# A change to a kernel

A Trainium2 kernel in raw Bass. Each change is traced through the code before it is run; then its result is given, and at the end why.

## The inputs

From the reference program:

~~~python
D_MODEL = 1024
BATCH = 1
SEQ = 256
DEPTH = 1
HEAD_DIM = 64
DIL_GROUPS = ((128, 1), (512, 4), (2048, 16))
A_HEADS_PER_GROUP = 4
A_HEADS = A_HEADS_PER_GROUP * len(DIL_GROUPS)
A_OUT = A_HEADS_PER_GROUP * HEAD_DIM
B_HEADS = 4
B_V_DIM = 2 * HEAD_DIM
B_OUT = B_HEADS * B_V_DIM
C_HEADS = 4
C_OUT = C_HEADS * HEAD_DIM
IDX_HEADS = 8
IDX_DIM = 64
TOPK_MAX = 256
D_FF = 2816
NUM_BUCKETS = 32
MAX_DISTANCE = 2048
BIAS_HEADS = A_HEADS + B_HEADS + C_HEADS
Q_BLOCK = 128
RMS_EPS = 1e-6
A_QKV_COLS = 3 * A_HEADS * HEAD_DIM
B_QK_COLS = 4 * B_HEADS * HEAD_DIM
B_V_COLS = B_HEADS * B_V_DIM
C_COLS = C_HEADS * HEAD_DIM + 2 * HEAD_DIM
IDX_COLS = IDX_HEADS * IDX_DIM + IDX_DIM + IDX_HEADS
GATE_COLS = 3 * D_MODEL
N_IN = A_QKV_COLS + B_QK_COLS + B_V_COLS + C_COLS + IDX_COLS + GATE_COLS
CTX_LEN = 256
GRID_W = 64
HY_WIDTH = 512
HY_BANDS = 16
HY_EMB = 2 * HY_BANDS + 1
HY_FILTER_ORDER = 64
HY_DECAY_TARGET = 1e-2
HY_DECAY_SHORT = 0.3
HY_DECAY_LONG = 1.5
def setup_inputs(seed=0):
    out = dict(first_inputs(seed))
    for name, value in second_inputs(seed + 1).items():
        if name != "x":
            out[name + "_2"] = value
    return out
def setup_inputs(seed=0):
    import zlib
    import numpy as np
    out = dict(_drawn_inputs(seed))
    spreads = {}
    factors = {'diff_lambda': 3.464,
     'hy_conv_b_2': 3.187,
     'hy_ffn_b1_2': 4.201,
     'hy_ffn_b2_2': 2.736,
     'hy_freq_2': 7.518,
     'rw_ln_b_2': 7.163}
    for name, (base, spread) in spreads.items():
        noise = np.random.default_rng([zlib.crc32(name.encode()), seed]).standard_normal(out[name].shape)
        drawn = base * np.exp(spread * noise) if base else spread * noise
        out[name] = jnp.asarray(drawn.astype(out[name].dtype))
    for name, factor in factors.items():
        out[name] = (out[name] * factor).astype(out[name].dtype)
    return out
~~~

## The kernel

This version passes the check below. Parts that the changes do not touch are left out, as marked.

~~~python
import math
from contextlib import ExitStack
import concourse.bass as bass
import numpy as np
from concourse import mybir
P = 128
T = 256
TT = T // P
D = 1024
KC = D // P
D_FF = 2816
FC = D_FF // P
# ... lines 13 to 20 left out
EPS = 1e-6
# ... lines 22 to 28 left out
NE, CAP, D_EXP = 16, 32, 2048
# ... lines 30 to 34 left out
AX_X = mybir.AxisListType.X
# ... lines 36 to 41 left out
        self.src, self.first = [], {}
    def mark(self, name):
        self.first[name] = len(self.src)
# ... lines 45 to 68 left out
        self.nc, self.ctx, self.phase, self.made = nc, ctx, phase, {}
# ... lines 70 to 80 left out
        self.eng, self.sem, self.n = eng, sem, 0
# ... lines 82 to 93 left out
    st = g.stream
# ... lines 95 to 99 left out
        dst = g.ring[:, i % R, 0:n]
# ... lines 101 to 112 left out
def split_hi(nc, g, act, i):
    s, n = i, g.stream.src[i][0]
    wait_tile(g, act, i)
    if s >= H:
        act.wait_ge(g.split_used, s - H + 1)
    nc.scalar.copy(g.whi[:, s % H, 0:n], g.ring[:, i % R, 0:n]).then_inc(g.hi_done, 1)
def split_lo(nc, g, dve, i):
    s, n = i, g.stream.src[i][0]
    dve.wait_ge(g.hi_done, s + 1)
    nc.vector.tensor_tensor(g.wlo[:, s % H, 0:n], g.ring[:, i % R, 0:n], g.whi[:, s % H, 0:n].bitcast(F32),
                            ALU.subtract).then_inc(g.tiles_split, 1)
def split_pair(g, pe, i, k):
    s, n = i, g.stream.src[i][0]
    pe.wait_ge(g.tiles_split, s + 1)
    return [w[:, s % H, 0:n].rearrange("p (k n) -> p k n", k=k) for w in (g.whi, g.wlo)]
def wait_used(g, eng, i):
    eng.wait_ge(g.split_used, i + 1)
# ... lines 130 to 136 left out
def product3(nc, out, lhs, rhs, start, stop, shared=False):
    nc.tensor.matmul(out, lhs[0], rhs[0], start=start, stop=False, skip_group_check=shared)
    nc.tensor.matmul(out, lhs[0], rhs[1], start=False, stop=False, skip_group_check=shared)
    return nc.tensor.matmul(out, lhs[1], rhs[0], start=False, stop=stop, skip_group_check=shared)
def rms_transposed(g, nc, S, src, dst, gain, shift):
    xn, ss, ps = g.xn, g.ss, g.ps
# ... lines 143 to 149 left out
        nc.vector.tensor_scalar(ss[:, 2:4], ss[:, 0:2], 1.0 / D, EPS, ALU.mult, ALU.add).then_inc(S["mean"], 1)
# ... lines 151 to 153 left out
            nc.vector.tensor_scalar(xn[:, t], src[:, t], ss[:, 4 + t:5 + t], None, ALU.mult).then_inc(S["normed"], 1)
# ... lines 155 to 181 left out
        self.nc, self.g, self.S, self.src, self.xn, self.j = nc, g, S, src, xn, j
# ... lines 183 to 201 left out
        t, half = q // 2, q % 2
# ... lines 203 to 207 left out
        t, half = q // 2, q % 2
# ... lines 209 to 229 left out
        self.nc, self.g, self.S, self.src, self.gain, self.pair, self.first = nc, g, S, src, gain, pair, first
    def quarter(self, q, k):
        t, half = self.order[q]
        kk = 4 * half + k
# ... lines 234 to 236 left out
        for q, (t, half) in enumerate(self.order):
# ... lines 238 to 244 left out
        nc, g, S = self.nc, self.g, self.S
# ... lines 246 to 258 left out
        nc, g, S = self.nc, self.g, self.S
# ... lines 260 to 268 left out
        nc.vector.tensor_scalar(g.ss[:, 2:4], g.ss[:, 0:2], 1.0 / D, EPS, ALU.mult, ALU.add).then_inc(S["mean"], 1)
# ... lines 270 to 273 left out
        S = Sems(nc, ctx, "setup")
# ... lines 275 to 280 left out
        block = ctx.enter_context(nc.Block(no_gpsimd_drain=True))
# ... lines 282 to 307 left out
        def _(sp):
            load_tiles(g, sp, R)
            sp.dma_start(buckets[:, 0:BIAS_HEADS], I["rel_bias"]).then_inc(S["buckets"], 16)
            sp.dma_start(buckets[:, BIAS_HEADS:], I["k_onehot"]).then_inc(S["buckets"], 16)
            sp.dma_start(dmask[:], I["k_dmask"]).then_inc(S["buckets"], 16)
            sp.dma_start(lamv[:, 0:256], I["diff_lambda"].rearrange("l a b -> l (a b)").to_broadcast([P, 256])
                         ).then_inc(S["lam"], 16)
            sp.wait_ge(S["dbias"], 1)
            sp.dma_start(g.bias_dram, dbias[:]).then_inc(S["stored"], 16)
            sp.wait_ge(S["stored"], 16)
        @block.tensor
        def _(pe):
            pe.wait_ge(S["rows"], n_rows[0])
            nc.tensor.transpose(g.ps[:, 0, 0:NA], rows[0:NA, 0, :], g.ident[0:NA, 0:NA])
            nc.tensor.transpose(g.ps[:, 1, 0:NB], rows[0:NB, 1, :], g.ident[0:NB, 0:NB]).then_inc(S["cols"], 1)
            pe.wait_ge(S["buckets"], 48)
            nc.tensor.matmul(g.ps[0:BIAS_HEADS, 2, 0:DIST], buckets[:, 0:BIAS_HEADS], buckets[:, BIAS_HEADS:],
                             start=True, stop=True).then_inc(S["bias_ps"], 1)
# ... lines 326 to 345 left out
        S = Sems(nc, ctx, name)
        side = beside(S, ctx, name) if beside else None
        late = [ctx.enter_context(nc.sbuf_tensor(f"{name}_late_{part}", [P, LATE, T], F32R)) for part in ("hi", "lo")]
        early = [ctx.enter_context(nc.sbuf_tensor(f"{name}_hid_{part}", [P, FC - LATE, T], F32R)) for part in ("hi", "lo")]
        silu = ctx.enter_context(nc.sbuf_tensor(f"{name}_silu", [P, 2, 2 * T], F32))
        tmp = ctx.enter_context(nc.sbuf_tensor(f"{name}_tmp", [P, 2 * T], F32))
        split_buffers(nc, ctx, g, name)
        xt, ps = g.xt2, g.ps
        first = g.stream.first[name]
# ... lines 355 to 359 left out
        block = ctx.enter_context(nc.Block(no_gpsimd_drain=True))
# ... lines 361 to 368 left out
        def _(sp):
            if side:
                side.start_loads(sp)
                for k in range(2 * pairs):
                    load_tiles(g, sp, first + k + R + 1)
                    side.load(sp, k)
                side.load_context(sp)
            load_tiles(g, sp, down0 + pairs + R)
            if side:
                side.store(sp)
# ... lines 379 to 497 left out
        S = Sems(nc, ctx, "mix")
        def sb(name, shape):
            return ctx.enter_context(nc.sbuf_tensor(name, shape, F32))
        pr = sb("proj", [P, TT, N_IN])
        ps = g.ps
# ... lines 503 to 511 left out
            def _(sp):
                load_tiles(g, sp, in0 + n_in + R)
            @block.tensor
            def _(pe):
                entry.pe(pe)
                for k in range(n_in):
                    if k >= 4:
                        pe.wait_ge(S1["copied"], k - 3)
                    column_product(nc, g, pe, in0 + k, ps[:, k % 4, :], entry if k == 0 else None)
# ... lines 521 to 525 left out
            def _(act):
                entry.act(act)
                act.wait_ge(S1["rstd"], 1)
                def copy(k):
                    wait_used(g, act, in0 + k)
                    dst, src = copy_out(k)
                    for t in range(TT):
                        ins = nc.scalar.activation(dst[:, t], src[:, t], ACT.Copy, scale=g.ss[:, 6 + t:7 + t])
                    ins.then_inc(S1["copied"], 1)
                with_splits(lambda i: split_hi(nc, g, act, i) if i >= in0 + 2 else None, tiles, copy)
            @block.vector
            def _(dve):
                entry.dve(dve)
                for i in tiles[2:]:
                    split_lo(nc, g, dve, i)
# ... lines 541 to 544 left out
        S = Sems(nc, ctx, "att")
        def sb(name, shape):
            return ctx.enter_context(nc.sbuf_tensor(name, shape, F32))
        ps = g.ps
# ... lines 549 to 559 left out
            def _(sp):
                skew = bass.AP(tensor=g.bias_dram.tensor, offset=0, ap=[[1, P], [DIST, BIAS_HEADS], [1, T]])
                sp.dma_start(g.bias[:], skew).then_inc(S1["skewed"], 16)
                sp.dma_start(flip[:], g.I["k_flip"]).then_inc(S1["skewed"], 16)
# ... lines 564 to 594 left out
            def _(pool):
                pool.wait_ge(S1["inverse"], 1)
                for n in (1, 3, 5):
                    nc.gpsimd.tensor_tensor(*scaled(n), ALU.mult).then_inc(S1["unit1"], 1)
# ... lines 599 to 607 left out
                    nc.vector.tensor_reduce(hs[:, t, h0:h0 + heads], s3, AX_X, ALU.add).then_inc(S1["summed"], 1)
                dve.wait_ge(S1["summed"], len(parts))
                nc.vector.tensor_scalar(hs[:, :, 0:45], hs[:, :, 0:45], 1.0 / HD, EPS, ALU.mult, ALU.add).then_inc(S1["mean"], 1)
# ... lines 611 to 662 left out
        S = Sems(nc, ctx, "idx")
        def sb(name, shape):
            return ctx.enter_context(nc.sbuf_tensor(name, shape, F32))
        relu = sb("relu", [P, 2, 2, T])
        wix = sb("wix", [P, TT, IDX_HEADS])
        ps = g.ps
        block = ctx.enter_context(nc.Block(no_gpsimd_drain=True))
# ... lines 670 to 682 left out
        def _(act):
            for i, (t, m) in enumerate(pairs):
                nk = causal_keys(t)[0]
                act.wait_ge(S["raw"], i + 1)
                if i >= 2:
                    act.wait_ge(S["added"], 2 * (i - 1))
                b = 2 * (i % 2)
                nc.scalar.activation(relu[:, i % 2, :, 0:nk], ps[:, b:b + 2, 0:nk], ACT.Relu, scale=HD ** -0.5).then_inc(S["relu"], 1)
# ... lines 691 to 713 left out
        ch(nc.vector.match_replace(out=wk, in_to_replace=top[:], in_values=src, imm_value=-3e38))
# ... lines 715 to 731 left out
        S = Sems(nc, ctx, "sm")
        def sb(name, shape):
            return ctx.enter_context(nc.sbuf_tensor(name, shape, F32))
        lg = sb("logits", [P, 2, 4, T])
        pt = sb("probs_t", [P, 2, 8, P])
        st = sb("stats", [P, 2, 16])
        rden = sb("rden", [P, 4, 4])
        ps, o = g.ps, g.o
        top, cnt = sb("top", [P, 8]), sb("cnt", [P, 4])
        work, sel = pr[:, 0, T:2 * T], pr[:, 0, 2 * T:5 * T].rearrange("p (k n) -> p k n", k=3)
        steps = [(u, h0 + h, t) for u in "ab" for h0 in (0, 2) for t in range(TT) for h in range(2)] + [("c", 0, t) for t in range(TT)]
        block = ctx.enter_context(nc.Block(no_gpsimd_drain=True))
# ... lines 744 to 925 left out
def column_product(nc, g, pe, i, bank, entry=None):
# ... lines 927 to 942 left out
def turn_rows(nc, g, pe, S, src, dst_name, n, bank0=0):
    q = 0
    for t in range(TT):
        for half in range(n // 4):
# ... lines 947 to 953 left out
def turned_place(g, dst, q, n, bank0=0):
    t, half = q // (n // 4), q % (n // 4)
    return (dst[:, 4 * half:4 * half + 4, P * t:P * t + P],
            g.ps[:, bank0 + q % 2, :].rearrange("p (k n) -> p k n", k=4))
def turned_hi(nc, g, act, S, pair, dst_name, n, bank0=0):
    for q in range(TT * n // 4):
        act.wait_ge(S[dst_name + "_turned"], q + 1)
        nc.scalar.copy(*turned_place(g, pair[0], q, n, bank0)).then_inc(S[dst_name + "_hi"], 1)
def turned_lo(nc, g, dve, S, pair, dst_name, n, bank0=0):
    for q in range(TT * n // 4):
        dve.wait_ge(S[dst_name + "_hi"], q + 1)
        lo, src = turned_place(g, pair[1], q, n, bank0)
        hi = turned_place(g, pair[0], q, n, bank0)[0]
        nc.vector.tensor_tensor(lo, src, hi.bitcast(F32), ALU.subtract).then_inc(S[dst_name], 1)
def mixer_out(nc, g, pr):
    with ExitStack() as ctx:
        S = Sems(nc, ctx, "mo")
        def sb(name, shape):
            return ctx.enter_context(nc.sbuf_tensor(name, shape, F32))
        ps, o = g.ps, g.o
        split_buffers(nc, ctx, g, "mixout")
        y, tmp, sq = pr[:, :, 0:D], pr[:, :, D:2 * D], pr[:, :, 2 * D:2 * D + 512]
        st = sb("st", [P, TT, 8])
        dnorm = col(g, "diff_out_norm")
        br0 = g.stream.first["w_branch_a"]
        out0 = g.stream.first["w_out"]
        a, c, b0, b1 = range(br0, br0 + 4)
        block = ctx.enter_context(nc.Block(no_gpsimd_drain=True))
# ... lines 982 to 991 left out
        def summed(bank, t):
            return ps[:, bank + 2 * t:bank + 2 * t + 2, :].rearrange("p b n -> p (b n)")
        @block.sync
        def _(sp):
            load_tiles(g, sp, out0 + 4 + R)
        @block.scalar
        def _(act):
            def hi_o(q):
                act.wait_ge(S["ot_turned"], q + 1)
                dst, from_ = turned_o(0, q)
# ... lines 1002 to 1005 left out
            def gates(branch):
# ... lines 1007 to 1036 left out
        def _(pool):
            for t in range(TT):
                pool.wait_ge(S["gated"], 3 + t)
                nc.gpsimd.tensor_tensor(y[:, t], y[:, t], tmp[:, t], ALU.add).then_inc(S["y_ac"], 1)
        @block.vector
        def _(dve):
            ch = Chain(dve, S["dve"])
            v = nc.vector
            def lo_o(q):
                dve.wait_ge(S["ot_hi"], q + 1)
                dst, from_ = turned_o(1, q)
                hi = turned_o(0, q)[0].bitcast(F32)
# ... lines 1049 to 1059 left out
            def lo_y(q):
                dve.wait_ge(S["yt_hi"], q + 1)
                dst, from_ = turned_y(1, q)
                v.tensor_tensor(dst, from_, turned_y(0, q)[0].bitcast(F32), ALU.subtract).then_inc(S["yt"], 1)
# ... lines 1064 to 1068 left out
            v.tensor_scalar(st[:, :, 0:4], st[:, :, 0:4], 1.0 / P, EPS, ALU.mult, ALU.add).then_inc(S["mean"], 1)
# ... lines 1070 to 1081 left out
            for t in range(TT):
                gate("c", t, tmp[:, t], 0).then_inc(S["gated"], 1)
            split_lo(nc, g, dve, b1)
            def add_b(t):
                dve.wait_ge(S["y_ac"], t + 1)
                ch(gate("b", t, tmp[:, t], 4))
                v.tensor_tensor(y[:, t], y[:, t], tmp[:, t], ALU.add).then_inc(S["y"], 1)
# ... lines 1089 to 1098 left out
            for t in range(TT):
                if t:
                    wait_used(g, dve, out0 + 3)
# ... lines 1102 to 1106 left out
        def _(pe):
            def turn(src, t, chunks, bank, turned):
                for n, k in enumerate(chunks):
                    mm = nc.tensor.transpose(ps[:, bank, P * n:P * n + P], src[:, t, P * k:P * k + P], g.ident[:])
                mm.then_inc(S[turned], 1)
# ... lines 1112 to 1122 left out
            part(a, 1, 0, 4, True, True).then_inc(g.split_used, 1)
# ... lines 1124 to 1128 left out
            part(c, 1, 6, 0, True, True).then_inc(g.split_used, 1)
# ... lines 1130 to 1133 left out
            part(b0, 1, 2, 4, True, False).then_inc(g.split_used, 1)
# ... lines 1135 to 1137 left out
            part(b1, 1, 4, 4, False, True).then_inc(g.split_used, 1)
# ... lines 1139 to 1141 left out
            for half in range(2):
                turn(y, 1, range(4 * half, 4 * half + 4), 2 + half, "yt_turned")
            part(out0 + 1, 0, 2, 4, False, False)
            pe.wait_ge(S["yt"], 3)
            part(out0, 1, 0, 4, True, False).then_inc(g.split_used, 1)
            part(out0 + 1, 1, 2, 4, False, False).then_inc(g.split_used, 1)
            pe.wait_ge(S["yt"], 4)
            part(out0 + 2, 0, 4, 4, False, False)
            part(out0 + 3, 0, 6, 4, False, True).then_inc(S["first_summed"], 1)
            part(out0 + 2, 1, 4, 4, False, False).then_inc(g.split_used, 1)
            part(out0 + 3, 1, 6, 4, False, True).then_inc(g.split_used, 1)
def token_product(nc, g, pe, lhs, i0, n_tiles, k0=0):
    for m in range(n_tiles):
        w = split_pair(g, pe, i0 + m, 2)
        for c in range(2):
            k = 2 * m + c
            for t in range(TT):
                for n in range(2):
# ... lines 1160 to 1165 stand in the diff
    g.ps = ctx.enter_context(nc.psum_tensor("ps", [P, 8, 512], F32))
    g.ring = sb("ring", [P, R, WT])
    g.ident, g.va, g.vb = sb("ident", [P, P]), sb("va", [P, NA]), sb("vb", [P, NB])
    g.ones = sb("ones", [P, T])
    g.lam, g.ss = sb("lam", [P, 1]), sb("ss", [P, 8])
    g.x, g.xquarter = sb("x", [P, TT, D]), sb("xquarter", [P, 4, P])
    g.xt2 = [ctx.enter_context(nc.sbuf_tensor(f"xt_{part}", [P, KC, T], F32R)) for part in ("hi", "lo")]
    g.tile_loaded = [ctx.enter_context(nc.semaphore(f"tile_loaded_{i}")) for i in range(R)]
    g.hi_done, g.tiles_split, g.split_used = (
        ctx.enter_context(nc.semaphore(n)) for n in ("hi_done", "tiles_split", "split_used"))
# ... lines 1176 to 1190 left out
def first_block(nc, g, I, ctx, dump=None):
    with ExitStack() as mine:
        def sb(name, shape):
            return mine.enter_context(nc.sbuf_tensor(name, shape, F32))
        g.o, g.bias = sb("o", [P, TT, D]), sb("bias", [P, BIAS_HEADS, T])
        g.xn = g.o
# ... lines 1197 to 1204 left out
def constants():
    ident = np.eye(P, dtype=np.float32)
# ... lines 1207 to 1224 left out
CH = 32
NCH = T // CH
PAIRS = 4
# ... lines 1228 to 1231 left out
TPE = 3 * KC
ER = 16
EXPERTS_PER_TURN = 2
# ... lines 1235 to 1249 left out
class Modulation:
    steps = {k: 2 if k in (2, 5, 8, 11, 14) else 1 for k in range(2, 21)}
    TAPS, NORM, LAST, SPEC = 6, 12, 13, 14
    def __init__(self, nc, g, I, S, ctx, name):
        def sb(nm, shape, scope=ctx):
            return scope.enter_context(nc.sbuf_tensor(f"{name}_{nm}", shape, F32))
        self.nc, self.g, self.I, self.S, self.ps = nc, g, I, S, g.ps
# ... lines 1257 to 1262 left out
        self.csil, self.rows, self.sel = sb("csil", [P, KC, 32]), sb("mod_rows", [P, 2, 256]), sb("mod_sel", [P, 2])
        self.post, self.slot = sb("post", [P, 2, KC]), sb("mod_tile", [P, WT])
        self.post_rows = sb("post_rows", [2 * KC, P])
        self.cx = self.slot[:].rearrange("p (t n) -> p t n", t=TT)
        self.normed = Normed(nc, g, S, self.cx, g.xn, 1)
# ... lines 1268 to 1275 left out
        I, S = self.I, self.S
        sp.dma_start(self.sel[:], I["k_modsel"]).then_inc(S["sel"], 16)
        for dst, src in ((self.feat[:], I["k_feat"]), (self.w1[:], I["hy_ffn_w1_2"][0]), (self.w2[:], I["hy_ffn_w2_2"][0]),
                         (self.w3[:], I["hy_ffn_w3_2"][0])):
            sp.dma_start(dst, src).then_inc(S["ffn_in"], 16)
        for dst, src in ((self.fz[:], I["k_fz"].rearrange("(t p) n -> p t n", p=P)),
                         (self.decay[:], I["k_decay"].rearrange("(t p) n -> p t n", p=P))):
# ... lines 1283 to 1298 left out
        S = self.S
# ... lines 1300 to 1303 left out
        S, ps, mm_, fz = self.S, self.ps, self.nc.tensor.matmul, self.fz
# ... lines 1305 to 1395 left out
        S, nc, g = self.S, self.nc, self.g
# ... lines 1397 to 1400 left out
        S, nc = self.S, self.nc
# ... lines 1402 to 1421 left out
        S, tt = self.S, self.nc.gpsimd.tensor_tensor
        ch = Chain(pool, S["pool"])
# ... lines 1424 to 1431 left out
        S, g, ps, v, arg, k2 = self.S, self.g, self.ps, self.nc.vector, self.arg, self.k2
# ... lines 1433 to 1466 left out
        S, g, v = self.S, self.g, self.nc.vector
# ... lines 1468 to 1473 left out
            v.tensor_tensor(self.post[:, j], m3[:, KC * m:KC * m + KC, 0], col(g, name, 0, KC), ALU.mult).then_inc(S["post"], 1)
# ... lines 1475 to 1481 left out
def feature_product(g, nc, pe, S, i0, n_chunks, x, banks=4, after={}):
# ... lines 1483 to 1502 left out
def mix_neighbours(v, ch, dst, src, own, prev, nxt, add=None):
# ... lines 1504 to 1514 left out
    def __init__(self, nc, g, I, S, sb, keys, banks, squares=None):
        self.nc, self.g, self.I, self.S, self.keys, self.banks = nc, g, I, S, keys, banks
# ... lines 1517 to 1554 left out
        kk = self.g.kk[:].rearrange("p c t -> p (c t)")
# ... lines 1556 to 1559 left out
        S = Sems(nc, ctx, "ctx")
        def sb(name, shape):
            return ctx.enter_context(nc.sbuf_tensor(name, shape, F32))
        raw = sb("ctx_raw", [P, 9, T])
        normed = Normed(nc, g, S, g.x, g.xn, 0)
# ... lines 1565 to 1570 left out
        def _(sp):
            units.load(sp)
            load_tiles(g, sp, i0 + 5)
            load_lora(g, sp, I, 0)
            load_tiles(g, sp, i0 + 5 + R)
        @block.tensor
        def _(pe):
            feature_product(g, nc, pe, S, i0, 9, g.xt2, after={7: units.pe_sums, 8: units.pe_back})
        @block.gpsimd
        def _(pool):
            normed.pool(pool)
            pool.wait_ge(S["keys_mixed"], PAIRS)
            units.pool(pool)
# ... lines 1584 to 1628 left out
        def sb(name, shape):
            return ctx.enter_context(nc.sbuf_tensor("pj_" + name, shape, F32))
# ... lines 1631 to 1642 left out
        def _(sp):
            for dst, src in ((fz[:], I["k_fz"].rearrange("(t p) n -> p t n", p=P)), (gi[:], I["k_gi"].rearrange("(k p) n -> p k n", p=P)),
                             (alt[:], I["k_alt"])):
                sp.dma_start(dst, src).then_inc(S["consts"], 16)
            units.load(sp)
            load_lora(g, sp, I, 0)
            load_tiles(g, sp, i0 + nf // 2 + R)
# ... lines 1650 to 1652 left out
            def turn(pe):
                pe.wait_ge(S["z"], 1)
                for t in range(TT):
                    for c in range(4):
                        mm = nc.tensor.transpose(ps[:, 4 + t, P * c:P * c + P], zh[:, 4 + c, P * t:P * t + P], g.ident[:])
                mm.then_inc(S["zturn"], 1)
# ... lines 1659 to 1686 left out
        def _(pool):
            pool.wait_ge(S["mixed"], 8)
            nc.gpsimd.tensor_tensor(zh[:, 4:8], zh[:, 4:8], zh[:, 8:12], ALU.mult).then_inc(S["z"], 1)
            pool.wait_ge(S["mixed"], 16)
            units.pool(pool)
# ... lines 1692 to 1764 left out
        def sb(n, shape):
            return ctx.enter_context(nc.sbuf_tensor(f"{name}_{n}", shape, F32))
# ... lines 1767 to 1780 left out
        def sb(nm, shape):
            return ctx.enter_context(nc.sbuf_tensor(f"{name}i_{nm}", shape, F32))
# ... lines 1783 to 1801 left out
            def _(sp):
                sp.wait_ge(S["lora"], 1)
                load_lora(g, sp, I, 1)
# ... lines 1805 to 1919 left out
        def sb(nm, shape):
            return ctx.enter_context(nc.sbuf_tensor(f"{name}c_{nm}", shape, F32))
# ... lines 1922 to 2168 left out
class States:
# ... lines 2170 to 2174 left out
    def pe_step(self, pe, n):
# ... lines 2176 to 2178 left out
        if n < self.moves:
            for par in range(2):
                lo = HD * par
# ... lines 2182 to 2194 left out
        for pr in range(PAIRS):
            for par in range(2):
                lo = HD * par
# ... lines 2198 to 2223 left out
def recurrence_states(nc, g, store, part, st, ctx_only, name, d):
    with ExitStack() as ctx:
        S = Sems(nc, ctx, name + "s")
        states = States(nc, g, S, store, part, st, ctx_only, d)
        normed = Normed(nc, g, S, g.x, g.xn, 0) if ctx_only else None
        block = ctx.enter_context(nc.Block(no_gpsimd_drain=True))
        @block.tensor
        def _(pe):
            for n in range(NCH):
                states.pe_step(pe, n)
                if normed and n < 4:
                    normed.pe(pe, n)
        if normed:
            @block.scalar
            def _(act):
                for q in range(4):
                    normed.act_hi(act, q)
# ... lines 2241 to 2251 left out
def merge_phase(nc, g, I, z, yh, store):
    with ExitStack() as ctx:
        S = Sems(nc, ctx, "mg")
        def sb(name, shape):
            return ctx.enter_context(nc.sbuf_tensor("mg_" + name, shape, F32))
        gates, post = sb("gates", [P, TT, 2 * D]), sb("post", [P, D])
        lng, lnb, gup = sb("lng", [P, RW_WIDTH]), sb("lnb", [P, RW_WIDTH]), sb("gup", [P, RW_WIDTH])
        hsel = sb("hsel", [P, 2])
        slg, q = sb("slg", [P, T]), sb("q", [P, PAIRS, T])
# ... lines 2261 to 2263 left out
        mixed, tmp = sb("mixed", [P, TT, D]), sb("tmp", [P, TT, D])
        ss = sb("ss", [P, 8])
        y, vt = store["y"], store["v"]
        ps, v = g.ps, nc.vector
        i0, hy0, rw0, out0 = (g.stream.first[n] for n in ("w_gates", "hy_proj", "rw_proj", "w_out_2"))
# ... lines 2269 to 2271 left out
        def branch_rows(part, t):
            return (g.xt2[part][:, PAIRS:2 * PAIRS, P * t:P * t + P], ps[:, 1 + t, :].rearrange("p (c n) -> p c n", c=PAIRS))
        @block.sync
        def _(sp):
            for dst, src in ((lng[:], I["rw_ln_g_2"].to_broadcast([P, RW_WIDTH])), (lnb[:], I["rw_ln_b_2"].to_broadcast([P, RW_WIDTH])),
# ... lines 2277 to 2285 stand in the diff
                column_product(nc, g, pe, i0 + i, ps[:, i % 2, :])
            pe.wait_ge(S["consts"], 80)
            pe.wait_ge(S["slg"], 1)
            pe.wait_ge(S["q"], 1)
            pe.wait_ge(S["gates"], 8)
            for t in range(TT):
                mm_(ps[:, 2 + t, :], slg[:, P * t:P * t + P], gup[:], start=True, stop=True)
# ... lines 2293 to 2296 left out
            token_product(nc, g, pe, g.xt2, hy0, 2)
            pe.wait_ge(S["yrw"], 1)
            for t in range(TT):
                for c in range(PAIRS):
# ... lines 2301 to 2321 stand in the diff
                if k >= 2:
                    gate(k - 2)
            nc.scalar.copy(g.xt2[0][:, 0:4], yh[:]).then_inc(S["yh_hi"], 1)
            for i in (hy0 + 2, hy0 + 3, hy0 + 4):
                split_hi(nc, g, act, i)
# ... lines 2327 to 2342 stand in the diff
            for i in range(3):
                split_lo(nc, g, dve, i0 + i)
            for c in range(PAIRS):
                ch(v.scalar_tensor_tensor(q[:, c], z[:, c], col(g, "rw_r_k_2", c), store["kmod"][:, c], ALU.mult, ALU.mult))
            v.memset(ss[:, 6:8], 0.0).then_inc(S["q"], 1)
            ch(v.tensor_reduce(st[:, :, 0], heads(y), AX_X, ALU.add))
            ch(v.tensor_scalar(st[:, :, 0], st[:, :, 0], 1.0 / HD, None, ALU.mult))
            for t in range(TT):
                m3 = st[:, t, 0].unsqueeze(2).to_broadcast([P, RW_HEADS, HD])
                ch(v.tensor_tensor(cen[:, t].rearrange("p (h e) -> p h e", e=HD), y[:, t].rearrange("p (h e) -> p h e", e=HD), m3, ALU.subtract))
            ch(v.tensor_tensor(sq, cen[:], cen[:], ALU.mult))
            ch(v.tensor_reduce(st[:, :, 1], heads(sq), AX_X, ALU.add))
            v.tensor_scalar(st[:, :, 1], st[:, :, 1], 1.0 / HD, LN_EPS, ALU.mult, ALU.add).then_inc(S["var"], 1)
            for i in (3, 4):
                split_lo(nc, g, dve, i0 + i)
            dve.wait_ge(S["root"], 1)
            ch(v.reciprocal(st[:, :, 2], st[:, :, 2]))
# ... lines 2360 to 2365 left out
            for i in range(5, 10):
                split_lo(nc, g, dve, i0 + i)
            dve.wait_ge(S["yh_hi"], 1)
            v.tensor_tensor(g.xt2[1][:, 0:4], yh[:], g.xt2[0][:, 0:4].bitcast(F32), ALU.subtract).then_inc(S["yh"], 1)
            split_lo(nc, g, dve, hy0 + 2)
# ... lines 2371 to 2374 left out
                ch(v.tensor_tensor(y3, vt[:, t].rearrange("p (h e) -> p h e", e=HD), st[:, t, 3].unsqueeze(2).to_broadcast([P, RW_HEADS, HD]), ALU.mult))
                ch(v.tensor_tensor(y[:, t], y[:, t], cen[:, t], ALU.add))
                ins = v.tensor_tensor(y[:, t], y[:, t], ps[:, 2 + t, :], ALU.mult)
                ins.then_inc(S["yrw"], 1) if t else ch(ins)
# ... lines 2379 to 2408 stand in the diff
def load_expert_tile(nc, g, sp, I, e, j, n):
    slot = expert_slot(g, n)
    if j < 2 * KC:
        w = I[("exp_w1_2", "exp_w3_2")[j // KC]][0].rearrange("e (k p) f -> p (e k) f", p=P)
# ... lines 2413 to 2418 left out
def router_phase(nc, g, I, xet, mt, aff):
    with ExitStack() as ctx:
        S = Sems(nc, ctx, "rt")
        def sb(name, shape):
            return ctx.enter_context(nc.sbuf_tensor("rt_" + name, shape, F32))
# ... lines 2424 to 2432 stand in the diff
            sp.dma_start(rw[:], I["router_w_2"][0].rearrange("(k p) e -> p k e", p=P)).then_inc(S["consts"], 16)
            sp.dma_start(iota[:], I["k_iota"]).then_inc(S["consts"], 16)
            for j in range(ER):
# ... lines 2436 to 2494 stand in the diff
        S = Sems(nc, ctx, "ex")
        def sb(name, shape):
            return ctx.enter_context(nc.sbuf_tensor("ex_" + name, shape, F32))
        xe = sb("xe", [P, KC, CAP])
        silu, hid, ht = sb("silu", [P, 512]), sb("hid", [P, 512]), sb("ht", [P, 4, P])
        wsel, wselt = sb("wsel", [P, TT, 4, CAP]), sb("wselt", [P, T])
        iota, ye, zero = sb("iota", [P, CAP]), sb("ye", [P, 512]), sb("zero", [P, 512])
        ss, post, tmp = sb("ss", [P, 8]), sb("post", [P, D]), sb("tmp", [P, TT, D])
# ... lines 2503 to 2505 left out
        turn = EXPERTS_PER_TURN * TPE
        def loaded(ee, n):
            return ee * (16 * turn // ER) + 16 * (n // ER + 1)
        @block.sync
        def _(sp):
            sp.dma_start(iota[:], I["k_iota"]).then_inc(S["consts"], 16)
            sp.dma_start(post[:], g.post_dram[0:1, 1].to_broadcast([P, D])).then_inc(S["consts"], 16)
# ... lines 2513 to 2515 left out
            with sp.Fori(1, NE // EXPERTS_PER_TURN) as ee:
                for n in range(turn):
                    sp.wait_ge(used, ee * turn + (n - ER + 1))
# ... lines 2519 to 2570 left out
        def _(act):
            with act.Fori(0, NE) as e:
# ... lines 2573 to 2575 left out
                nc.scalar.copy(wselt[:], ps[:, 6, 0:T]).then_inc(S["wselt"], 1)
                act.wait_ge(S["hturn"], e + 1)
                nc.scalar.copy(ht[:], ps[:, 6, :].rearrange("p (c q) -> p c q", c=4)).then_inc(S["ht"], 1)
                act.wait_ge(used, e * TPE + TPE)
                nc.scalar.copy(ye[:], ps[:, 7, :]).then_inc(S["ye"], 1)
            act.wait_ge(S["added"], NE)
            for t in range(TT):
                nc.scalar.activation(tmp[:, t].rearrange("p (b n) -> p b n", b=2), ps[:, 2 * t:2 * t + 2, :], ACT.Square,
                                     accum_out=ss[:, t:t + 1]).then_inc(S["ss"], 1)
            act.wait_ge(S["mean"], 1)
            nc.scalar.activation(ss[:, 4:6], ss[:, 2:4], ACT.Sqrt).then_inc(S["root"], 1)
        @block.vector
        def _(dve):
# ... lines 2589 to 2591 left out
            def prepare(e, static):
                one = (lambda x, i, n: x[:, :, i:i + n]) if static else (lambda x, i, n: x[:, :, bass.ds(i, n)])
                v.tensor_copy(xe[:], one(xet, e * CAP, CAP)).then_inc(S["xe"], 1)
# ... lines 2595 to 2614 left out
            for t in range(TT):
                bank = ps[:, 2 * t:2 * t + 2, :].rearrange("p b n -> p (b n)")
                ch(v.scalar_tensor_tensor(tmp[:, t], bank, ss[:, 4 + t:5 + t], post[:], ALU.mult, ALU.mult))
                v.tensor_tensor(g.x[:, t], g.x[:, t], tmp[:, t], ALU.add).then_inc(S["done"], 1)
def second_block(nc, g, I, out_dram, dump=None):
    with ExitStack() as ctx:
        def sb(name, shape):
            return ctx.enter_context(nc.sbuf_tensor(name, shape, F32))
        g.mod, g.scale, g.shift, g.own = sb("mod", [P, 96]), sb("scale", [P, 3, KC]), sb("shift", [P, 3, KC]), sb("own", [P, RWC])
        with ExitStack() as rec:
            def sr(name, shape):
                return rec.enter_context(nc.sbuf_tensor(name, shape, F32))
# ... lines 2627 to 2630 left out
            with ExitStack() as c1:
                g.xn = c1.enter_context(nc.sbuf_tensor("xn", [P, TT, D], F32))
# ... lines 2633 to 2643 left out
            with ExitStack() as c1:
                g.xn = c1.enter_context(nc.sbuf_tensor("xn_lat", [P, TT, D], F32))
# ... lines 2646 to 2656 left out
        xet, mt, aff = sb("xet", [P, KC, NE * CAP]), sb("mt", [P, TT, NE]), sb("aff", [P, TT, NE])
        with ExitStack() as c1:
            g.xn = c1.enter_context(nc.sbuf_tensor("xn_moe", [P, TT, D], F32))
            router_phase(nc, g, I, xet, mt, aff)
        expert_phase(nc, g, I, xet, mt, aff, out_dram)
def constants_2():
    f32 = np.float32
    sel = np.zeros((P, 2), f32)
# ... lines 2665 to 2736 left out
~~~

## The check

Each version is built for the chip and then run in the instruction-level simulator with its race detector on. The run must end, and the outputs must be finite and agree with the reference within bounds. A version can fail by a data race, a semaphore race, a deadlock, NaN or inf, wrong values, a read of memory that it has not written, or a refusal by the build. The simulator fills memory that was never written with NaN and refuses most reads of bytes that still belong to an earlier tile. The race detector takes semaphore waits and drains, with what follows from them, as order. Queue order serves between TensorE's matmuls and transposes, except in the row-tile case below; on another engine it does not order a compute instruction's write after an earlier compute instruction's read, whatever the distance. It also counts as data races, when nothing orders them, two engines on one PSUM bank and 32-partition quadrant, reads included; two matmuls from different row tiles of one tiling mode into one bank and quadrant; and two Pool instructions in which different Q7 cores both read or both write the same 16 partitions, the cores being counted from each operand's start partition. A wait on an engine's compute instruction covers its earlier compute instructions. Most reads of SBUF or PSUM bytes last written under another tensor's name are refused, padding included.

## Change 1, to the kernel above

~~~diff
--- before.py
+++ after.py
@@ -1160,6 +1160,13 @@
                     mm = product3(nc, g.ps[:, 4 + 2 * t + n, :], [x[:, k0 + k, P * t:P * t + P] for x in lhs],
                                   [x[:, c, 512 * n:512 * n + 512] for x in w], k == 0, k == 2 * n_tiles - 1)
         mm.then_inc(g.split_used, 1)
+def tile_product(nc, g, pe, lhs, i, t, k, first, last):
+    w = split_pair(g, pe, i, 2)
+    for c in range(2):
+        for n in range(2):
+            mm = product3(nc, g.ps[:, 4 + 2 * t + n, :], [x[:, k + c, P * t:P * t + P] for x in lhs],
+                          [x[:, c, 512 * n:512 * n + 512] for x in w], first and c == 0, last and c == 1)
+    return mm
 def allocate(nc, ctx, g):
     def sb(name, shape):
         return ctx.enter_context(nc.sbuf_tensor(name, shape, F32))
@@ -2277,9 +2284,25 @@
                              (gup[:], I["rw_g_up_2"][0]), (hsel[:], I["k_headsel"]), (post[:], g.post_dram[0:1, 0].to_broadcast([P, D]))):
                 sp.dma_start(dst, src).then_inc(S["consts"], 16)
             load_tiles(g, sp, out0 + 4 + R)
+        def turned_mixed(part, q):
+            return (g.xt2[part][:, 4 * (q % 2):4 * (q % 2) + 4, P * (q // 2):P * (q // 2) + P],
+                    ps[:, q, :].rearrange("p (k n) -> p k n", k=4))
+        def summed(t):
+            return ps[:, 4 + 2 * t:6 + 2 * t, :].rearrange("p b n -> p (b n)")
+        def wait_sum(eng, t, last, n):
+            if t:
+                wait_used(g, eng, last)
+            else:
+                eng.wait_ge(S["first_tile"], n)
         @block.tensor
         def _(pe):
             mm_ = nc.tensor.matmul
+            def turn(t):
+                for half in range(2):
+                    for k in range(4):
+                        kk = 4 * half + k
+                        mm = nc.tensor.transpose(ps[:, 2 * t + half, P * k:P * k + P], mixed[:, t, P * kk:P * kk + P], g.ident[:])
+                    mm.then_inc(S["mt_turned"], 1)
             for i in range(8):
                 if i >= 2:
                     pe.wait_ge(S["gates"], i - 1)
@@ -2301,21 +2324,38 @@
                     mm = nc.tensor.transpose(ps[:, 1 + t, P * c:P * c + P], y[:, t, P * c:P * c + P], g.ident[:])
             mm.then_inc(S["yturn"], 1)
             pe.wait_ge(S["yt"], 2)
-            pe.wait_ge(S["hy_read"], 2)
-            token_product(nc, g, pe, g.xt2, rw0, 2, PAIRS)
-            pe.wait_ge(S["mixed"], TT)
-            turn_rows(nc, g, pe, S, mixed, "mt", KC)
+            for t in range(TT):
+                pe.wait_ge(S["hy_read"], t + 1)
+                mm = tile_product(nc, g, pe, g.xt2, rw0, t, PAIRS, True, False)
+                if t:
+                    mm.then_inc(g.split_used, 1)
+                    pe.wait_ge(S["mixed"], 1)
+                    turn(0)
+                mm = tile_product(nc, g, pe, g.xt2, rw0 + 1, t, PAIRS + 2, False, True)
+                mm.then_inc(g.split_used, 1) if t else mm.then_inc(S["first_tile"], 1)
+            pe.wait_ge(S["mt"], 1)
+            tile_product(nc, g, pe, g.xt2, out0, 0, 0, True, False)
+            pe.wait_ge(S["mixed"], 2)
+            turn(1)
+            tile_product(nc, g, pe, g.xt2, out0 + 1, 0, 2, False, False)
+            pe.wait_ge(S["mt"], 3)
+            tile_product(nc, g, pe, g.xt2, out0, 1, 0, True, False).then_inc(g.split_used, 1)
+            tile_product(nc, g, pe, g.xt2, out0 + 1, 1, 2, False, False).then_inc(g.split_used, 1)
             pe.wait_ge(S["mt"], 4)
-            token_product(nc, g, pe, g.xt2, out0, 4)
+            tile_product(nc, g, pe, g.xt2, out0 + 2, 0, 4, False, False)
+            tile_product(nc, g, pe, g.xt2, out0 + 3, 0, 6, False, True).then_inc(S["first_tile"], 1)
+            tile_product(nc, g, pe, g.xt2, out0 + 2, 1, 4, False, False).then_inc(g.split_used, 1)
+            tile_product(nc, g, pe, g.xt2, out0 + 3, 1, 6, False, True).then_inc(g.split_used, 1)
         @block.scalar
         def _(act):
-            nc.scalar.activation(slg[:], z[:, 13, :], ACT.Sigmoid).then_inc(S["slg"], 1)
             def gate(i):
                 wait_used(g, act, i0 + i)
                 nc.scalar.activation(gates[:, :, 256 * i:256 * i + 256],
                                      ps[:, i % 2, :].rearrange("p (t n) -> p t n", t=TT), ACT.Sigmoid).then_inc(S["gates"], 1)
             for k in range(10):
                 split_hi(nc, g, act, i0 + k)
+                if k == 1:
+                    nc.scalar.activation(slg[:], z[:, 13, :], ACT.Sigmoid).then_inc(S["slg"], 1)
                 if k == 4:
                     act.wait_ge(S["var"], 1)
                     nc.scalar.activation(st[:, :, 2], st[:, :, 1], ACT.Sqrt).then_inc(S["root"], 1)
@@ -2327,16 +2367,23 @@
             act.wait_ge(S["yturn"], 1)
             for t in range(TT):
                 nc.scalar.copy(*branch_rows(0, t)).then_inc(S["yt_hi"], 1)
-            for i in (out0 + 1, out0 + 2):
+            split_hi(nc, g, act, out0 + 1)
+            def hi(q):
+                act.wait_ge(S["mt_turned"], q + 1)
+                nc.scalar.copy(*turned_mixed(0, q)).then_inc(S["mt_hi"], 1)
+            for q in range(4):
+                hi(q)
+            for i in (out0 + 2, out0 + 3):
                 split_hi(nc, g, act, i)
-            turned_hi(nc, g, act, S, g.xt2, "mt", KC)
-            split_hi(nc, g, act, out0 + 3)
-            wait_used(g, act, out0 + 3)
-            for t in range(TT):
-                nc.scalar.activation(tmp[:, t].rearrange("p (b n) -> p b n", b=2), ps[:, 4 + 2 * t:6 + 2 * t, :], ACT.Square,
-                                     accum_out=ss[:, t:t + 1]).then_inc(S["ss"], 1)
-            act.wait_ge(S["mean"], 1)
-            nc.scalar.activation(ss[:, 4:6], ss[:, 2:4], ACT.Sqrt).then_inc(S["root2"], 1)
+            for t in range(TT):
+                wait_sum(act, t, out0 + 3, 2)
+                nc.scalar.activation(tmp[:, t], summed(t), ACT.Square, accum_out=ss[:, t:t + 1]).then_inc(S["ss"], 1)
+                act.wait_ge(S["mean"], t + 1)
+                nc.scalar.activation(ss[:, 4 + t:5 + t], ss[:, 2 + t:3 + t], ACT.Sqrt).then_inc(S["root2"], 1)
+                act.wait_ge(S["x"], t + 1)
+                nc.scalar.activation(tmp[:, t], g.x[:, t], ACT.Square, accum_out=g.ss[:, t:t + 1]).then_inc(S["next_ss"], 1)
+                act.wait_ge(S["next_mean"], t + 1)
+                nc.scalar.activation(g.ss[:, 4 + t:5 + t], g.ss[:, 2 + t:3 + t], ACT.Sqrt).then_inc(S["next_root"], 1)
         @block.vector
         def _(dve):
             ch = Chain(dve, S["dve"])
@@ -2379,30 +2426,41 @@
             split_lo(nc, g, dve, hy0 + 3)
             wait_used(g, dve, hy0 + 1)
             for t in range(TT):
-                bank = ps[:, 4 + 2 * t:6 + 2 * t, :].rearrange("p b n -> p (b n)")
-                v.tensor_tensor(mixed[:, t], bank, gates[:, t, 0:D], ALU.mult).then_inc(S["hy_read"], 1)
+                v.tensor_tensor(mixed[:, t], summed(t), gates[:, t, 0:D], ALU.mult).then_inc(S["hy_read"], 1)
             for t in range(TT):
                 dve.wait_ge(S["yt_hi"], t + 1)
                 lo, src = branch_rows(1, t)
                 v.tensor_tensor(lo, src, branch_rows(0, t)[0].bitcast(F32), ALU.subtract).then_inc(S["yt"], 1)
+            def mix(t):
+                wait_sum(dve, t, rw0 + 1, 1)
+                ch(v.tensor_tensor(tmp[:, t], summed(t), gates[:, t, D:2 * D], ALU.mult))
+                v.tensor_tensor(mixed[:, t], mixed[:, t], tmp[:, t], ALU.add).then_inc(S["mixed"], 1)
+            def lo(q):
+                dve.wait_ge(S["mt_hi"], q + 1)
+                dst, from_ = turned_mixed(1, q)
+                v.tensor_tensor(dst, from_, turned_mixed(0, q)[0].bitcast(F32), ALU.subtract).then_inc(S["mt"], 1)
+            mix(0)
             split_lo(nc, g, dve, out0)
-            wait_used(g, dve, rw0 + 1)
-            for t in range(TT):
-                bank = ps[:, 4 + 2 * t:6 + 2 * t, :].rearrange("p b n -> p (b n)")
-                ch(v.tensor_tensor(tmp[:, t], bank, gates[:, t, D:2 * D], ALU.mult))
-                v.tensor_tensor(mixed[:, t], mixed[:, t], tmp[:, t], ALU.add).then_inc(S["mixed"], 1)
-            for i in (out0 + 1, out0 + 2):
+            lo(0)
+            lo(1)
+            mix(1)
+            split_lo(nc, g, dve, out0 + 1)
+            lo(2)
+            lo(3)
+            for i in (out0 + 2, out0 + 3):
                 split_lo(nc, g, dve, i)
-            turned_lo(nc, g, dve, S, g.xt2, "mt", KC)
-            split_lo(nc, g, dve, out0 + 3)
-            dve.wait_ge(S["ss"], TT)
-            v.tensor_scalar(ss[:, 2:4], ss[:, 0:2], 1.0 / D, EPS, ALU.mult, ALU.add).then_inc(S["mean"], 1)
-            dve.wait_ge(S["root2"], 1)
-            ch(v.reciprocal(ss[:, 4:6], ss[:, 4:6]))
-            for t in range(TT):
-                bank = ps[:, 4 + 2 * t:6 + 2 * t, :].rearrange("p b n -> p (b n)")
-                ch(v.scalar_tensor_tensor(tmp[:, t], bank, ss[:, 4 + t:5 + t], post[:], ALU.mult, ALU.mult))
-                ch(v.tensor_tensor(g.x[:, t], g.x[:, t], tmp[:, t], ALU.add))
+            for t in range(TT):
+                one = slice(t, t + 1)
+                dve.wait_ge(S["ss"], t + 1)
+                v.tensor_scalar(ss[:, 2 + t:3 + t], ss[:, one], 1.0 / D, EPS, ALU.mult, ALU.add).then_inc(S["mean"], 1)
+                dve.wait_ge(S["root2"], t + 1)
+                ch(v.reciprocal(ss[:, 4 + t:5 + t], ss[:, 4 + t:5 + t]))
+                ch(v.scalar_tensor_tensor(tmp[:, t], summed(t), ss[:, 4 + t:5 + t], post[:], ALU.mult, ALU.mult))
+                v.tensor_tensor(g.x[:, t], g.x[:, t], tmp[:, t], ALU.add).then_inc(S["x"], 1)
+                dve.wait_ge(S["next_ss"], t + 1)
+                v.tensor_scalar(g.ss[:, 2 + t:3 + t], g.ss[:, one], 1.0 / D, EPS, ALU.mult, ALU.add).then_inc(S["next_mean"], 1)
+                dve.wait_ge(S["next_root"], t + 1)
+                ch(v.reciprocal(g.ss[:, 6 + t:7 + t], g.ss[:, 4 + t:5 + t]))
 def expert_slot(g, n):
     i = n % ER
     return g.ring[:, i, :] if i < R else g.ex_ring[:, i - R, :]
@@ -2424,9 +2482,12 @@
         rw, iota = sb("w", [P, KC, NE]), sb("iota", [P, CAP])
         st, at = sb("st", [P, TT, 4]), sb("at", [NE, T])
         work, top, cnt, sel = sb("work", [NE, T]), sb("top", [NE, 8]), sb("cnt", [NE, 4]), sb("sel", [NE, 3, T])
-        pick, xt = sb("pick", [P, TT, NE, CAP]), sb("xt", [P, KC, T])
+        with ExitStack() as early:
+            xt = early.enter_context(nc.sbuf_tensor("rt_xt", [P, KC, T], F32))
+        xn_lo, xn_hi = (ctx.enter_context(nc.sbuf_tensor(f"rt_xn_{part}", [P, TT, D], F32R)) for part in ("lo", "hi"))
+        pick = ctx.enter_context(nc.sbuf_tensor("rt_pick", [P, TT, NE, CAP], F32R))
         ps, v = g.ps, nc.vector
-        act_n, dve_n, pe_n = rms_transposed(g, nc, S, g.x, xt, g.scale[:, 2, :], g.shift[:, 2, :])
+        gain, shift = g.scale[:, 2, :], g.shift[:, 2, :]
         block = ctx.enter_context(nc.Block(no_gpsimd_drain=True))
         @block.sync
         def _(sp):
@@ -2436,59 +2497,87 @@
                 load_expert_tile(nc, g, sp, I, 0, j, j)
         @block.tensor
         def _(pe):
-            pe_n(pe)
+            for t in range(TT):
+                pe.wait_ge(S["normed"], t + 1)
+                for k in range(KC):
+                    mm = nc.tensor.transpose(ps[:, k // 2, T * (k % 2) + P * t:T * (k % 2) + P * t + P], g.xn[:, t, P * k:P * k + P], g.ident[:])
+            mm.then_inc(S["turned"], 1)
+            pe.wait_ge(S["xt_early"], 2)
+            pe.wait_ge(S["xt_late"], 2)
             pe.wait_ge(S["consts"], 32)
             for t in range(TT):
                 for k in range(KC):
-                    mm = nc.tensor.matmul(ps[:, 2, NE * t:NE * t + NE], xt[:, k, P * t:P * t + P], rw[:, k], start=k == 0, stop=k == KC - 1)
+                    mm = nc.tensor.matmul(ps[:, 4, NE * t:NE * t + NE], xt[:, k, P * t:P * t + P], rw[:, k], start=k == 0, stop=k == KC - 1)
             mm.then_inc(S["logits"], 1)
             pe.wait_ge(S["aff"], 1)
             for t in range(TT):
-                mm = nc.tensor.transpose(ps[0:NE, 3, P * t:P * t + P], aff[:, t], g.ident[:])
+                mm = nc.tensor.transpose(ps[0:NE, 5, P * t:P * t + P], aff[:, t], g.ident[:])
             mm.then_inc(S["afft"], 1)
             pe.wait_ge(S["slots"], 1)
             for t in range(TT):
-                mm = nc.tensor.transpose(ps[:, 4, NE * t:NE * t + NE], sel[:, 0, P * t:P * t + P], g.ident[0:NE, 0:NE])
+                mm = nc.tensor.transpose(ps[:, 6, NE * t:NE * t + NE], sel[:, 0, P * t:P * t + P], g.ident[0:NE, 0:NE])
             mm.then_inc(S["slott"], 1)
             pe.wait_ge(S["pick"], TT)
+            pe.wait_ge(S["xn_lo"], TT)
             for k in range(KC):
-                if k >= 2:
-                    pe.wait_ge(S["xet"], k - 1)
+                if k >= 4:
+                    pe.wait_ge(S["xet"], k - 3)
                 for t in range(TT):
-                    mm = nc.tensor.matmul(ps[:, 5 + k % 2, :], g.xn[:, t, P * k:P * k + P], pick[:, t].rearrange("p e s -> p (e s)"),
-                                          start=t == 0, stop=t == TT - 1)
+                    for n, x in enumerate((xn_hi, xn_lo)):
+                        mm = nc.tensor.matmul(ps[:, k % 4, :], x[:, t, P * k:P * k + P], pick[:, t].rearrange("p e s -> p (e s)"),
+                                              start=t == 0 and n == 0, stop=t == TT - 1 and n == 1)
                 mm.then_inc(S["gathered"], 1)
         @block.scalar
         def _(act):
-            act_n(act)
+            act.wait_ge(S["turned"], 1)
+            for k in range(4, 8):
+                ins = nc.scalar.activation(xt[:, k], ps[:, k // 2, T * (k % 2):T * (k % 2) + T], ACT.Identity,
+                                           scale=gain[:, k:k + 1], bias=shift[:, k:k + 1])
+                if k > 5:
+                    ins.then_inc(S["xt_late"], 1)
             act.wait_ge(S["max"], 1)
             for t in range(TT):
-                nc.scalar.activation(aff[:, t], ps[:, 2, NE * t:NE * t + NE], ACT.Exp, bias=st[:, t, 1:2],
+                nc.scalar.activation(aff[:, t], ps[:, 4, NE * t:NE * t + NE], ACT.Exp, bias=st[:, t, 1:2],
                                      accum_out=st[:, t, 2:3]).then_inc(S["exp"], 1)
+            for t in range(TT):
+                nc.scalar.copy(xn_hi[:, t], g.xn[:, t]).then_inc(S["xn_hi"], 1)
+        @block.gpsimd
+        def _(pool):
+            pool.wait_ge(S["logits"], 1)
+            for t in range(TT):
+                pool.wait_ge(S["xn_hi"], t + 1)
+                nc.gpsimd.tensor_tensor(xn_lo[:, t], g.xn[:, t], xn_hi[:, t].bitcast(F32), ALU.subtract).then_inc(S["xn_lo"], 1)
         @block.vector
         def _(dve):
             ch = Chain(dve, S["dve"])
-            dve_n(dve, ch)
+            for t in range(TT):
+                v.tensor_scalar(g.xn[:, t], g.x[:, t], g.ss[:, 6 + t:7 + t], None, ALU.mult).then_inc(S["normed"], 1)
+            dve.wait_ge(S["turned"], 1)
+            for k in range(4):
+                ins = v.tensor_scalar(xt[:, k], ps[:, k // 2, T * (k % 2):T * (k % 2) + T], gain[:, k:k + 1], shift[:, k:k + 1],
+                                      ALU.mult, ALU.add)
+                if k > 1:
+                    ins.then_inc(S["xt_early"], 1)
             dve.wait_ge(S["logits"], 1)
-            ch(v.tensor_reduce(st[:, :, 0], ps[:, 2, 0:2 * NE].rearrange("p (t e) -> p t e", t=TT), AX_X, ALU.max))
+            ch(v.tensor_reduce(st[:, :, 0], ps[:, 4, 0:2 * NE].rearrange("p (t e) -> p t e", t=TT), AX_X, ALU.max))
             v.tensor_scalar(st[:, :, 1], st[:, :, 0], -1.0, None, ALU.mult).then_inc(S["max"], 1)
             dve.wait_ge(S["exp"], TT)
             ch(v.reciprocal(st[:, :, 3], st[:, :, 2]))
             v.tensor_tensor(aff[:], aff[:], st[:, :, 3:4].to_broadcast([P, TT, NE]), ALU.mult).then_inc(S["aff"], 1)
             dve.wait_ge(S["afft"], 1)
-            ch(v.tensor_copy(at[:], ps[0:NE, 3, 0:T]))
+            ch(v.tensor_copy(at[:], ps[0:NE, 5, 0:T]))
             first_by_rank(nc, ch, at[:], work[:], top, sel, cnt, CAP, g.ones[0:NE, :])
             ch(v.tensor_tensor_scan(sel[:, 2], g.ones[0:NE, :], sel[:, 0], 0.0, ALU.mult, ALU.add))
             v.tensor_tensor(sel[:, 0], sel[:, 0], sel[:, 2], ALU.mult).then_inc(S["slots"], 1)
             dve.wait_ge(S["slott"], 1)
             dve.wait_ge(S["consts"], 32)
-            ch(v.tensor_copy(mt[:], ps[:, 4, 0:2 * NE].rearrange("p (t e) -> p t e", t=TT)))
+            ch(v.tensor_copy(mt[:], ps[:, 6, 0:2 * NE].rearrange("p (t e) -> p t e", t=TT)))
             for t in range(TT):
                 v.tensor_tensor(pick[:, t], mt[:, t].unsqueeze(2).to_broadcast([P, NE, CAP]),
                                 iota[:].unsqueeze(1).to_broadcast([P, NE, CAP]), ALU.is_equal).then_inc(S["pick"], 1)
             for k in range(KC):
                 dve.wait_ge(S["gathered"], k + 1)
-                v.tensor_scalar(xet[:, k, :], ps[:, 5 + k % 2, :], g.scale[:, 2, k:k + 1], g.shift[:, 2, k:k + 1],
+                v.tensor_scalar(xet[:, k, :], ps[:, k % 4, :], g.scale[:, 2, k:k + 1], g.shift[:, 2, k:k + 1],
                                 ALU.mult, ALU.add).then_inc(S["xet"], 1)
 def expert_phase(nc, g, I, xet, mt, aff, out_dram):
     with ExitStack() as ctx:
~~~

### Trace

1. The hunks, in order.
- `tile_product`: one token tile `t` into banks `4+2t+n`, waiting on `tiles_split`.
- `turned_mixed`, `summed`, `wait_sum`: bank `q`, `xt2` chunks `4*(q%2)..+3`, new semaphore `first_tile`; `turn(t)` transposes `mixed` into banks `2t`, `2t+1`.
- Merge PE: rw and out products split by `t`; `turn(0)`, `turn(1)` interleaved.
- Merge ACT: `slg` sigmoid moved to `k == 1`; `hi(0..3)` now precede `split_hi(out0+2)`; per-`t` norm, plus next-phase statistics in `g.ss`.
- Merge DVE: `mix`, `lo`, `split_lo` reordered; semaphores `x`, `next_*`.
- Router: `xt` in a scope closed at once, then `xn_lo`, `xn_hi`, `pick` (F32R); banks moved to 0-3, 4, 5, 6; new Pool block.

2. Tile numbering. `token_product(..., hy0, 2)` uses hy0 and hy0+1. ACT splits `hy0+2, hy0+3, hy0+4`, then `out0+1`. So rw0 = hy0+2 and out0 = hy0+4. `H` is defined in lines left out. In the passing code ACT runs `split_hi(out0+2)` before `turned_hi`, and PE cannot use tile out0 until `mt` is 4. That split waits `split_used >= out0+3-H`, while only out0 increments exist at that point. Hence H >= 3. The old order defers `split_hi(out0+3)` until after `turned_hi`, which fits H = 3; a larger H only loosens the waits below.

3. `split_used` count on PE. At t=0, tile rw0 has no increment and rw0+1 raises `first_tile` to 1. At t=1, rw0 brings `split_used` to rw0+1 and rw0+1 brings it to rw0+2 = out0. The out tiles at t=1 bring out0+1, out0+2, and at the end out0+3, out0+4. `first_tile` reaches 2 at (out0+3, t=0). The totals equal the old code, one per tile. `wait_sum(dve,1,rw0+1,1)` waits out0; `wait_sum(act,1,out0+3,2)` waits out0+4. Both values are reached.

4. Is there a cycle of waits, with H = 3?
- `split_hi(out0)` waits out0-2 = hy0+2, given by the hy product.
- `split_hi(out0+1)` waits rw0+1, given by PE's first product at t=1. That needs `hy_read` 2 and `tiles_split` rw0+1, both earlier on DVE.
- `turn(0)` needs `mixed` 1. `mix(0)` needs `first_tile` 1, already raised, and tile rw0+1 was split by `split_lo(hy0 + 3)`.
- PE `mt` 1 comes from `lo(0)`, after `hi(0)`; `split_lo(out0)` precedes it.
- `turn(1)` needs `mix(1)`, which follows `lo(1)` and waits out0.
- (out0+1, t=0) needs `split_lo(out0+1)`, which follows `mix(1)`.
- `mt` 3 and 4 come from `lo(2)`, `lo(3)`, after `hi(2)`, `hi(3)`, which need `turn(1)`.
- `split_hi(out0+2)` waits out0; `split_hi(out0+3)` waits out0+1, given after `mt` 3.
Every wait is fed by an instruction that does not depend on it, so no deadlock forms.

5. PSUM banks 0-3 in the merge. `turn(0)` writes banks 0 and 1. Bank 1 was read by the `yt_hi` copy and the `yt` subtract; `pe.wait_ge(S["yt"], 2)` covers both. Bank 0's sigmoids fall under `gates` 8. `turn(1)` writes banks 2 and 3: `yt` 2 covers bank 2, `yrw` covers the gate reads of both. ACT `hi(1)` on bank 1 can overlap DVE `lo(0)` on bank 0, different banks. Each `lo(q)` waits `mt_hi` q+1 before touching bank q.

6. Banks 4-7 in the merge. (out0, t=0) overwrites banks 4, 5 after `mixed` 1, which covers `mix(0)`'s read. (out0, t=1) overwrites 6, 7 after `mixed` 2. Each of the four accumulation groups owns a bank, so one group's `start` cannot clear another's bits; the transposes in between go to banks 0-3. ACT's Square of `summed(0)` waits `first_tile` 2, and PE afterwards writes only banks 6, 7. DVE reads `summed(t)` after `root2` t+1, behind ACT's read.

7. `g.xt2` overwrites. `hi(0)` writes chunks 0-3, columns 0:128, last read by the hy product, which precedes `turn(0)` on PE. `hi(1)` writes chunks 4-7, columns 0:128, read by the t=0 rw products, also before `turn(0)`. The product issued after `turn(0)` reads chunks 6, 7 at columns 128:256, disjoint bytes. `hi(3)` overwrites those after `mt_turned` 4, which covers that product. PE reads: (out0+1, t=0) needs chunks 2, 3 at t=0, under `mt` 1. The t=1 pair needs q=2, under `mt` 3. Chunks 4-7 for both t fall under `mt` 4. All reads are fed.

8. The tail on `tmp`, `ss`, `g.ss`. ACT's first Square into `tmp[:,0]` follows `hi_done`/`tiles_split` through PE's `first_tile` 2, so `mix` is finished. DVE writes `tmp[:,t]` after `ss`; ACT's second Square into it waits `x` t+1, which covers DVE's read. Columns of `ss` and `g.ss` differ per t, and each hand-over has its own counter (`ss`, `mean`, `root2`, `next_ss`, `next_mean`, `next_root`). The final reciprocal sits in `ch`.

9. The aliased `xt`. Its 8 KiB per partition (8×256×4) are freed, and `xn_lo` (2×1024×4 = 8 KiB) is the next allocation, so it may take the same bytes. `xn_lo` is written by Pool after `logits` 1, when PE has read all of `xt`. `xn_hi` comes after and is written by ACT after `max`, also behind `logits`. `xt` is fully written under its own name (k 0-3 by DVE, 4-7 by ACT) before PE reads it, and `xn_lo` is fully written before `xn_lo` TT. Growth is 8 KiB; the total cannot be formed from the printed lines.

10. Router banks. Transposes put chunk k in bank k//2; DVE reads banks 0, 1 and ACT banks 2, 3, both after `turned`. `xt_early` counts k=2, 3 and `xt_late` k=6, 7, each reaching 2. Logits use bank 4: t=1's `start` clears bits only after t=0's group is complete, and the data stays. DVE's reduce precedes `max`, which ACT waits for. The gather reuses bank k%4: k=4 waits `xet` 1, k=7 waits `xet` 4, the read of bank 3.

11. Router values and operands. `g.ss[:,6+t]` holds the reciprocal root of the updated `g.x`, carried across the block boundary. `g.xn` reaches ACT through `turned` and Pool through `logits`. `pick` holds 0 or 1, so hi·pick + lo·pick gathers `xn` over four matmuls, with `start` only at t=0, n=0. All three matmul operands are F32R. Pool touches SBUF only, from partition 0, so each core stays on its own 16 partitions. DVE already writes F32R from a `tensor_tensor` in `turned_lo`; no printed Pool instruction writes F32R, and the Trainium skill does not say whether the build accepts it.

12. Weighing. No race, cycle or miscount follows from the printed lines. The riskiest new access is Pool's write of `xn_lo` over `xt`'s bytes, closed by `pool.wait_ge(S["logits"], 1)`. The remaining doubts are a build refusal of the F32R Pool output or of the extra space, neither shown. The version is expected to pass.

Verdict before the run: it passes the check (chance of passing: 76 in 100).

### Result

The version passed the check. It also gave the right result on a Trainium2 chip.

## Why change 1 passed

A near version failed with a data race:

~~~text
PsumBankConflict: PSUM bank conflict (core 0): Activation READ(ps) and the earlier DVE READ(ps) both use PSUM bank 0, partitions 0-31, and nothing orders them: the earlier instruction is DVE instruction #1161 and engine Activation is only synchronized with DVE instructions through #1160.
[cut]
~~~

From that version to this one (the hunks that bear on the fault; 2 others are left out):

~~~diff
--- before.py
+++ after.py
@@ -2529,9 +2531,9 @@
         def _(act):
             act.wait_ge(S["turned"], 1)
-            for k in (1, 3, 5, 7):
+            for k in range(4, 8):
                 ins = nc.scalar.activation(xt[:, k], ps[:, k // 2, T * (k % 2):T * (k % 2) + T], ACT.Identity,
                                            scale=gain[:, k:k + 1], bias=shift[:, k:k + 1])
-                if k > 3:
-                    ins.then_inc(S["xt_odd"], 1)
+                if k > 5:
+                    ins.then_inc(S["xt_late"], 1)
             act.wait_ge(S["max"], 1)
             for t in range(TT):
@@ -2552,9 +2554,9 @@
                 v.tensor_scalar(g.xn[:, t], g.x[:, t], g.ss[:, 6 + t:7 + t], None, ALU.mult).then_inc(S["normed"], 1)
             dve.wait_ge(S["turned"], 1)
-            for k in (0, 2, 4, 6):
+            for k in range(4):
                 ins = v.tensor_scalar(xt[:, k], ps[:, k // 2, T * (k % 2):T * (k % 2) + T], gain[:, k:k + 1], shift[:, k:k + 1],
                                       ALU.mult, ALU.add)
-                if k > 2:
-                    ins.then_inc(S["xt_even"], 1)
+                if k > 1:
+                    ins.then_inc(S["xt_early"], 1)
             dve.wait_ge(S["logits"], 1)
             ch(v.tensor_reduce(st[:, :, 0], ps[:, 4, 0:2 * NE].rearrange("p (t e) -> p t e", t=TT), AX_X, ALU.max))
~~~

The near version broke in the router's evacuation of the transposed rows. The transposes put chunk k in `ps[:, k // 2, ...]`, so two chunks share each bank, and both ScalarE and VectorE read them after only `S["turned"]`. Nothing orders the two engines against each other there.

The passing version splits by bank: DVE's `for k in range(4)` reads banks 0 and 1, ACT's `for k in range(4, 8)` reads banks 2 and 3.

The near version split by parity: DVE `(0, 2, 4, 6)`, ACT `(1, 3, 5, 7)`. Chunks 0 and 1 both lie in bank 0, at columns 0:256 and 256:512. The message reports an Activation read and an earlier DVE read of bank 0, partitions 0-31, unordered; likely ACT's k=1 against DVE's k=0.

The rule comes from the Trainium skill, "PSUM — Partial Sum Buffer": two engines on one bank and quadrant at once raise a collision error, read against read and disjoint columns included, and colliding reads mostly return wrong data. Message and page agree. The near version on a chip: not run.

The later overwrite of `xt`'s possible bytes by `xn_lo` is held by `pool.wait_ge(S["logits"], 1)`, and also through `S["xn_hi"]`, which ACT raises only after `S["max"]` and so after `logits`; a run without the `logits` wait: not run.

The trace in hindsight. Step 10 decided it: it mapped chunk k to bank k//2 and found DVE on banks 0, 1 and ACT on banks 2, 3. Step 2 inferred H >= 3 from the passing code, since `H` is left out, and step 4 rested on that. Step 5's reads of banks 2 and 3 under `yrw` are printed, in `v.tensor_tensor(y[:, t], y[:, t], ps[:, 2 + t, :], ALU.mult)`. Step 9's aliasing of `xt` and `xn_lo` was a guess about the allocator. Step 12 named the `xn_lo` write as riskiest; the near run points at the bank split instead. The result settles both open doubts: the build accepted Pool's F32R output and the added space.

To carry over. When a PSUM evacuation is shared between ScalarE and VectorE with no wait between them, compute the bank and 32-partition quadrant of every chunk each engine reads and check that the two sets are disjoint; disjoint columns of one bank and quadrant are not enough.
